# A change to a kernel

A Trainium2 kernel in raw Bass. Each change is traced through the code before it is run; then its result is given, and at the end why.

## The inputs

From the reference program:

~~~python
D_MODEL = 1024
BATCH = 1
SEQ = 512
DEPTH = 1
N_MEM = 256
CONV_CH = D_MODEL
CONV_WIDTH = 31
N_HEADS = 8
HEAD_DIM = D_MODEL // N_HEADS
ATTN_W = N_HEADS * HEAD_DIM
IDX_HEADS = 8
IDX_DIM = 64
TOPK_MAX = 256
Q_BLOCK = 128
X_HEADS = 4
X_HEAD_DIM = 128
X_W = X_HEADS * X_HEAD_DIM
D_FF = 4 * D_MODEL
EPS = 1e-6
IN_SIZES = (CONV_CH, CONV_CH, ATTN_W, ATTN_W, ATTN_W, IDX_HEADS * IDX_DIM, IDX_DIM, IDX_HEADS, D_MODEL, D_MODEL)
IN_WIDTH = sum(IN_SIZES)
ML_HEADS = 4
ML_QK = 64
ML_V = 128
ML_CONV = 4
ML_CHUNK = 64
MLA_HEADS = 8
MLA_NOPE = 64
MLA_ROPE = 32
MLA_V = 64
MLA_Q_RANK = 256
MLA_KV_RANK = 128
ROPE_THETA = 10000.0
D_FF_2 = 4 * D_MODEL
ML_WIDTH = ML_HEADS * ML_V
MLA_WIDTH = MLA_HEADS * MLA_V
MIX_WIDTH = ML_WIDTH + MLA_WIDTH
QK_COLS = 2 * ML_HEADS * ML_QK
GATE_COLS = 2 * ML_HEADS
IN_WIDTH_2 = QK_COLS + 2 * ML_WIDTH + GATE_COLS + MLA_Q_RANK + MLA_KV_RANK + MLA_ROPE
_drawn_inputs = setup_inputs
def setup_inputs(seed=0):
    out = dict(first_inputs(seed))
    for name, value in second_inputs(seed + 1).items():
        if name != "x":
            out[name + "_2"] = value
    return out
def setup_inputs(seed=0):
    import zlib
    import numpy as np
    out = dict(_drawn_inputs(seed))
    spreads = {}
    factors = {'norm_mix_g': 3.359,
     'b_gate': 8.0,
     'conv_ln_g': 5.128,
     'conv_ln_b': 5.342,
     'norm_x_g': 8.0,
     'norm_mem_g': 8.0,
     'conv_b_2': 15.195,
     'q_norm_2': 7.379,
     'kv_norm_2': 2.695,
     'norm_ffn_g': 4.187,
     'ml_head_norm_2': 7.511}
    for name, (base, spread) in spreads.items():
        noise = np.random.default_rng([zlib.crc32(name.encode()), seed]).standard_normal(out[name].shape)
        drawn = base * np.exp(spread * noise) if base else spread * noise
        out[name] = jnp.asarray(drawn.astype(out[name].dtype))
    for name, factor in factors.items():
        out[name] = (out[name] * factor).astype(out[name].dtype)
    return out
~~~

## The kernel

This version passes the check below. Parts that the changes do not touch are left out, as marked.

~~~python
from contextlib import ExitStack
import numpy as np
import concourse.bass as bass
from concourse import mybir
ALU = mybir.AluOpType
ACT = mybir.ActivationFunctionType
AX = mybir.AxisListType
F32 = mybir.dt.float32
F32R = mybir.dt.float32r
I32 = mybir.dt.int32
P = 128
D = 1024
KB = D // P
T = 512
TB = T // P
# ... lines 16 to 44 left out
CH = {}
_n = 0
for _name, _count in STAGES:
    CH[_name] = _n
# ... lines 49 to 53 left out
O = {}
_n = 0
for _name, _count in OUTS:
    O[_name] = _n
# ... lines 58 to 74 left out
    _n += _count
NCOLS = _n
CONSTS = [("ident", P), ("ones", P), ("bias", T), ("maskT", P), ("misc", 8)]
CON = {}
_n = 0
for _name, _count in CONSTS:
    CON[_name] = _n
    _n += _count
NCONST = _n
EPS_COL, INV_COL, SIGN_COL, ONE_COL = 0, 1, 2, 3
TWO_PI = float(2 * np.pi)
PI_SAFE = float(np.nextafter(np.float32(np.pi), np.float32(0)))
PI_HI = 6.28125
PI_MID = float(np.float32(np.floor((TWO_PI - PI_HI) * 2.0 ** 21) / 2.0 ** 21))
PI_LO = float(np.float32(TWO_PI - PI_HI - PI_MID))
ROUND = 12582912.0
SEMAPHORES = """
angles centred cn_hi_done cn_ready cn_scaled conv_done convact_ready cq_squared f_hi f_ready f_sq floors_done
gains_ready gate_step gated gates_done gates_late gates_turned gcols_done hg_hi hg_ready ki_split kr_moved
kv_keys_done kv_odd kv_values_done late_landed ln_added ln_hi ln_inv ln_root ln_scaled ln_silu ln_squared ln_sum
logits_ready mean2 mem_added mem_scaled mem_squared mix_added mix_hi mix_ready ml_conv ml_decay ml_den ml_diag
ml_floor ml_gated ml_hi ml_inv ml_mrow ml_ones ml_out ml_ready ml_root ml_s ml_sT ml_saved ml_scaled ml_sq
ml_turned ml_var norm2 o_gated o_hi o_ready o_scaled o_turned ox_first pT_copied pT_ready p_inv p_ready p_scaled
pad_zeroed post_added post_first post_scaled post_summed pv_done q_moved q_roped q_zeroed qi_split qk_pad
qk_rows_zeroed qk_silu relu_ready res_sq res_sqg rope_done rope_q rope_step row_step rows_done rstd_ready
rt_cols rt_done rt_turned s_masked s_ready scales_ready score_added sines spread_done squares
squares_added ssq_added ssqg_added start_hi start_ready start_scaled stat_ready stat_root tap_done topk_done
topk_step uq_out vm_rows wi_copied wi_turned x2_done x2_gained y_pool y_scaled y_written half_done half_rooted half_sums part_sq part_ssq
"""
ML_EVERY, ML_START = 7, 3
ML_END = ML_EVERY * (ML_HEADS - 1) + ML_START + 13
BESIDE = [3, 3, 2, 4, 4, 4, 4, 3, 3, 2, 0, 2, 2, 2, 1, 1, 2, 1, 2, 1, 1, 1, 2, 1, 2, 1, 1, 1]
BESIDE_DONE = {2: 0, 4: 1, 6: 2, 9: 3, 15: 4, 21: 5, 27: 6}
BESIDE_BANK = 7
CONV_AT = {0: 0, 5: 1}
SILU_AT = {4: (0, 2), 10: (1, 3)}
KEYS_AT = {0: (1,), 4: (2, 3), 8: (4, 5), 10: (6, 7)}
GATES_AT = 1
EARLY_GATES = 13
# ... lines 114 to 120 stand in the diff
MEM_SUMS_AT = 4
def program(nc, stream, xT, memT, cols_in, consts_in, pos_in, out):
    with ExitStack() as ctx:
        def sem(name):
            return ctx.enter_context(nc.semaphore(name))
        def at(name, shape, offset, dt=F32):
            return nc.alloc_sbuf_tensor_at(name, shape, dt, offset=offset)
        W0, A0, B0, C0 = 2048, 34816, 67584, 101376
        G0, H0, QK0, BIAS0, KX0, TMP0, CON0 = 134144, 166912, 183296, 191488, 199680, 207872, 220160
        w_hi = at("w_hi", [P, RING, 1024], W0, F32R)
        w_raw = at("w_raw", [P, RING, 1024], W0 + 16384)
        w_lo = at("w_lo", [P, RING, 1024], W0 + 16384, F32R)
        a_hi = at("a_hi", [P, KB, T], A0, F32R)
        a_lo = at("a_lo", [P, KB, T], A0 + 16384, F32R)
        b_hi = at("b_hi", [P, KB, T], B0, F32R)
        b_lo = at("b_lo", [P, KB, T], B0 + 17408, F32R)
        c_hi = at("c_hi", [P, KB, T], C0, F32R)
        c_lo = at("c_lo", [P, KB, T], C0 + 16384, F32R)
        conv_in = at("conv_in", [P, KB, PAD + T], B0)
        conv_io = at("conv_io", [P, KB, T], B0 + 17408)
        gate_c = at("gate_c", [P, KB, T], G0)
        gate_a = at("gate_a", [P, KB, T], G0 + 16384)
        res = at("res", [P, KB, T], H0)
        values = at("values", [P, TB, D], H0)
        qT = at("qT", [P, 2, T], QK0)
        kT = at("kT", [P, 2, T], QK0 + 4096)
        rstd = at("rstd", [P, T], QK0)
        ssq = at("ssq", [P, T], QK0 + 2048)
        sq = at("sq", [P, 2, T], QK0 + 4096)
        bias = at("bias", [P, TB, T], BIAS0)
        kxT = at("kxT", [P, XH, M], KX0)
        vx = at("vx", [P, MB, XH * P], KX0 + 4096)
        probs = at("probs", [P, 2, T], TMP0 + 4096)
        probsT = at("probsT", [P, 2, T], TMP0 + 8192)
        cols = at("cols", [P, NCOLS], CON0)
        consts = at("consts", [P, NCONST], CON0 + 1792)
        small0 = CON0 + 1792 + NCONST * 4
        top8 = at("top8", [P, 3, 8], small0)
        wiT = at("wiT", [P, TB, IDX_HEADS], small0 + 96)
# ... lines 160 to 165 stand in the diff
        gcols = at("gcols", [P, 2, TB, ML_HEADS], small0 + 2528)
        fcols = at("fcols", [P, TB, ML_HEADS], small0 + 2656)
        mcol = at("mcol", [P, 4, TB], small0 + 2720)
        ncol = at("ncol", [P, TB], small0 + 2784)
        spread = at("spread", [P, TB, P], TMP0 + 8192)
        x_raw = at("x_raw", [P, KB, T], G0)
        xu_hi = at("xu_hi", [P, KB, T], C0, F32R)
        xu_lo = at("xu_lo", [P, KB, T], C0 + 16384, F32R)
        mem_raw = at("mem_raw", [P, KB, M], G0 + 16384)
        mem_sq = at("mem_sq", [P, KB, M], G0 + 24576)
        mem_hi = at("mem_hi", [P, KB, M], B0 + 17408, F32R)
        mem_lo = at("mem_lo", [P, KB, M], B0 + 25600, F32R)
        mem_rstd = at("mem_rstd", [P, M + MB], TMP0)
        x_sq = at("x_sq", [P, KB, T], B0 + 17408)
        qi_parts = at("qi_parts", [P, IDX_HEADS, T], C0, F32R)
        ki_hi = at("ki_hi", [P, T], C0 + 16384, F32R)
        ki_lo = at("ki_lo", [P, 2, T], C0 + 18432, F32R)
        wi_rows = at("wi_rows", [P, T], C0 + 26624)
        relu = at("relu", [P, 2, T], TMP0)
        score = bias
        ln_rstd = at("ln_rstd", [P, T], small0 + 480)
        ln_sq = at("ln_sq", [P, KB, T], B0)
        qxT = at("qxT", [P, XH, T], G0)
        xo_hi = at("xo_hi", [P, XH, T], C0, F32R)
        xo_lo = at("xo_lo", [P, XH, T], C0 + 16384, F32R)
        ff_t = at("ff_t", [P, 2, T], TMP0)
        ff_f = at("ff_f", [P, 2, T], TMP0 + 4096)
        ssq_g = at("ssq_g", [P, T], TMP0 + 8192)
        sq_g = at("sq_g", [P, T], TMP0 + 10240)
        cq_sq = at("cq_sq", [P, 3, T], TMP0)
        cq_rstd = at("cq_rstd", [P, 2, T], TMP0 + 6144)
        cq = at("cq", [P, 3, T], C0)
        cn_hi = at("cn_hi", [P, 3, T], TMP0, F32R)
        cn_lo = at("cn_lo", [P, 3, T], C0 + 24576, F32R)
        ogate = at("ogate", [P, ML_HEADS, T], C0 + 16384)
        qk_in = at("qk_in", [P, 4, ML_TAPS - 1 + T], G0)
        qk_ml = at("qk_ml", [P, 4, T], G0 + 8256)
        q_ml = [at(f"q_ml{h}", [P, T], o) for h, o in enumerate((G0, G0 + 4128, G0 + 2080, G0 + 6208))]
        v_ml = at("v_ml", [P, TB, ML_HEADS, ML_V + 1], G0 + 16448)
        v_mla = [at(f"v_mla{i}", [P, TB // 2, MLA_HEADS * MLA_V], o) for i, o in enumerate((B0 + 22528, G0 + 24704))]
# ... lines 206 to 208 left out
        ropet = at("ropet", [P, 2, T], G0 + 24704)
        angle = at("angle", [P, 2, T], G0)
        rot = at("rot", [P, 2, T], B0 + 22528)
        krT = at("krT", [P, T], B0 + 26624)
        posi = at("posi", [P, T], G0 + 4096, I32)
# ... lines 214 to 223 left out
        for k, hi, lo in ((4, B0 + 28672, B0 + 30720), (0, B0 + 2048, B0 + 4096), (5, C0 + 26624, C0 + 28672),
                          (6, C0 + 30720, B0 + 10240), (1, G0 + 28800, B0 + 26624)):
# ... lines 226 to 230 left out
        y_out = at("y_out", [P, KB, T], G0)
# ... lines 232 to 238 left out
        eps = con("misc", 1, EPS_COL)
# ... lines 240 to 243 left out
        w_lo_done = sem("w_lo_done")
# ... lines 245 to 253 left out
        sems = {n: sem(n) for n in SEMAPHORES.split()}
# ... lines 255 to 308 left out
        def _(pool):
            nc.gpsimd.memset(conv_in[:, :, 0:PAD], 0.0).then_inc(sems["pad_zeroed"], 1)
            def remainder(c, j):
                pool.wait_ge(w_hi_done, c + 1)
                nc.gpsimd.tensor_tensor(w_lo[:, j, :], w_raw[:, j, :], w_hi[:, j, :].bitcast(F32),
                                        ALU.subtract).then_inc(w_lo_done, 1)
# ... lines 315 to 321 left out
            pool.wait_ge(w_lo_done, CH["CQ"] // RING * RING)
# ... lines 323 to 327 left out
            pool.wait_ge(w_lo_done, CH["OA"])
# ... lines 329 to 381 left out
                    nc.gpsimd.tensor_tensor(y_out[:, j, t], ffy[:, j, t], res[:, j, t], ALU.add
                                            ).then_inc(sems["y_pool"], 1)
        @block.tensor
        def _(pe):
            def mm(o, l, r, start=True, stop=True):
                return nc.tensor.matmul(o, l, r, start=start, stop=stop)
            def three(o, wh, wl, xh, xl, start, stop):
                mm(o, wh, xh, start, False)
                mm(o, wh, xl, False, False)
                return mm(o, wl, xh, False, stop)
            def bank_free(o, first=None):
                if (o if first is None else first) >= DVE_FROM + RING:
                    pe.wait_ge(evac_dve, o - RING + 1 - DVE_FROM)
                elif first is not None or RING <= o <= DVE_FROM:
                    pe.wait_ge(evac_act, o - RING + 1)
            def chunk(c, slot, o, bank, hi, lo, width=T, ready=None, base=0, first=None, ks=range(KB)):
                if ks[0] == 0:
                    pe.wait_ge(w_lo_done, c + 1)
                    if o is not None:
                        bank_free(o, first)
                for k in ks:
                    if ready is not None:
                        pe.wait_ge(ready, base + k + 1)
                    m = three(ps[bank][:, 0:width], w_slot(w_hi, slot, k), w_slot(w_lo, slot, k),
                              hi[:, k, 0:width], lo[:, k, 0:width], k == 0, k == KB - 1)
                if ks[-1] == KB - 1:
                    m.then_inc(chunk_done, 1)
            def stage(name, n, hi, lo, width=T, ready=None, base=0):
                c0, o0 = CH[name], O[name]
                if n <= RING:
                    for j in range(n):
                        chunk(c0 + j, (c0 + j) % RING, o0 + j, (o0 + j) % RING, hi, lo, width,
                              ready if j == 0 else None, base)
                    return
                with pe.Fori(0, n // RING) as i:
                    for j in range(RING):
                        chunk(RING * i + c0 + j, (c0 + j) % RING, RING * i + (o0 + j), (o0 + j) % RING,
                              hi, lo, width, ready if j == 0 else None, base, first=o0 + j)
# ... lines 420 to 429 stand in the diff
                            k = 2 * t + kk
                            if ready is not None and b == 0:
                                pe.wait_ge(ready, base + k + 1)
                            o = ps[(o0 + b) % RING][:, :]
                            xh, xl = hi[:, k, b * P:(b + 1) * P], lo[:, k, b * P:(b + 1) * P]
                            wh, wl = w_slot(w_hi, slot, kk, T), w_slot(w_lo, slot, kk, T)
                            mm(o, xh, wh, k == 0, False)
                            mm(o, xh, wl, False, False)
                            m = mm(o, xl, wh, False, k == KB - 1)
                        if t == RING - 1 and b < blocks - 1:
                            m.then_inc(sems["rows_done"], 1)
                    m.then_inc(chunk_done, 1)
            def stat(n, bank, parts, width=T):
                for k, (s, v, part) in enumerate(parts):
                    if s is not None:
                        pe.wait_ge(s, v)
                    m = mm(ps[bank][:, 0:width], ones, part, k == 0, k == len(parts) - 1)
                m.then_inc(sems["stat_ready"], 1)
            def token_scales(squares, src, n, part=None, last=None):
                if part in (None, 0):
                    pe.wait_ge(*squares)
                    if last is not None:
                        pe.wait_ge(*last[0])
                    for tb in range(TB):
                        b = slice(tb * P, (tb + 1) * P)
                        m = mm(ps[STAT][:, tb:tb + 1], src[:, b], ones[:, 0:1], True, last is None)
                        if last is not None:
                            m = mm(ps[STAT][:, tb:tb + 1], last[1][:, b], ones[:, 0:1], False, True)
                    m.then_inc(sems["stat_ready"], 1)
                if part in (None, 1):
                    pe.wait_ge(sems["spread_done"], n)
                    for tb in range(TB):
                        m = mm(ps[5][:, tb * P:(tb + 1) * P], ones, spread[:, tb, :])
                    m.then_inc(sems["scales_ready"], 1)
            def attend(G0, n_heads, score, value, hook=None):
                n_units = 4 * n_heads
                def scores(n):
                    U, G, qb = 4 * G0 + n, G0 + n // 4, n % 4
                    if U >= 2:
                        pe.wait_ge(sems["p_ready"], U - 1)
                    score(G, qb, ps[4 + U % 2][:, 0:keys_of(G, qb)]).then_inc(sems["s_ready"], 1)
                def turn(n):
                    U, G, qb = 4 * G0 + n, G0 + n // 4, n % 4
                    pe.wait_ge(sems["p_scaled"], U + 1)
                    if U >= 2:
                        pe.wait_ge(sems["pT_copied"], U - 1)
                    for kb in range(keys_of(G, qb) // P):
                        r = slice(kb * P, (kb + 1) * P)
                        m = nc.tensor.transpose(turned_bank(U)[:, r], probs[:, U % 2, r], ident)
                    m.then_inc(sems["pT_ready"], 1)
                def values_out(n):
                    U, G, qb = 4 * G0 + n, G0 + n // 4, n % 4
                    pe.wait_ge(sems["pT_copied"], U + 1)
                    if qb == 0 and G > 0:
                        pe.wait_ge(sems["o_ready"], G)
                    nk = keys_of(G, qb) // P
                    for kb in range(nk):
                        m = mm(out_of(G)[0][:, qb * P:(qb + 1) * P], value(G, kb),
                               probsT[:, U % 2, kb * P:(kb + 1) * P], kb == 0, kb == nk - 1)
                    m.then_inc(sems["pv_done"], 1)
                scores(0)
                scores(1)
                for n in range(n_units):
                    if n + 2 < n_units:
                        scores(n + 2)
                    if hook is not None:
                        hook(n)
                    turn(n)
                    if n >= 1:
# ... lines 499 to 506 stand in the diff
                return beside
            def first_values():
                pe.wait_ge(w_hi_done, 1)
                for kk in range(2):
                    w = slice(kk * T, (kk + 1) * T)
                    pe.wait_ge(sems["start_hi"], kk + 1)
                    for b in range(TB):
                        mm(ps[b][:, :], xu_hi[:, kk, b * P:(b + 1) * P], w_hi[:, 0, w], kk == 0, False)
                pe.wait_ge(w_lo_done, 1)
                for kk in range(2):
                    w = slice(kk * T, (kk + 1) * T)
                    for b in range(TB):
                        mm(ps[b][:, :], xu_hi[:, kk, b * P:(b + 1) * P], w_lo[:, 0, w], False, False)
                for kk in range(2):
                    w = slice(kk * T, (kk + 1) * T)
                    pe.wait_ge(sems["start_ready"], kk + 1)
                    for b in range(TB):
# ... lines 524 to 531 stand in the diff
                    for tb in range(TB):
                        m = nc.tensor.transpose(ps[5][:, tb * IDX_HEADS:(tb + 1) * IDX_HEADS],
                                                wi_rows[0:IDX_HEADS, tb * P:(tb + 1) * P],
                                                ident[0:IDX_HEADS, 0:IDX_HEADS])
                    m.then_inc(sems["wi_turned"], 1)
                    pe.wait_ge(sems["ki_split"], 4)
                elif j == 2:
                    pe.wait_ge(evac_act, O["KI"] + 1)
                c, o = CH["QI"] + j, O["QI"] + j
                chunk(c, c % RING, o, o % RING, a_hi, a_lo)
            def mem_sums():
                pe.wait_ge(sems["mem_added"], 3)
                pe.wait_ge(sems["stat_root"], 1)
                mm(ps[4][:, 0:M], ones, mem_sq[:, 0, :])
                for b in range(MB):
                    m = mm(ps[4][:, M + b:M + b + 1], mem_sq[:, 0, b * P:(b + 1) * P], ones[:, 0:1])
                m.then_inc(sems["stat_ready"], 1)
            def mem_keys(j, part):
                c, o = CH["MK"] + j, O["MK"] + j
                ks = (range(0, 3), range(3, 6), range(6, 8))[part]
                chunk(c, c % RING, o, o % RING, mem_hi, mem_lo, M, sems["start_ready"] if j == 0 else None, 2 * KB,
                      ks=ks)
            def mem_values(t, b):
                c, o = CH["MV"] + t, O["MV"] + b
                if b == 0:
                    pe.wait_ge(w_lo_done, c + 1)
                if t == 0:
                    bank_free(o)
                for kk in range(2):
                    k = 2 * t + kk
                    xh, xl = mem_hi[:, k, b * P:(b + 1) * P], mem_lo[:, k, b * P:(b + 1) * P]
                    wh, wl = w_slot(w_hi, c % RING, kk, T), w_slot(w_lo, c % RING, kk, T)
                    mm(ps[o % RING][:, :], xh, wh, k == 0, False)
                    mm(ps[o % RING][:, :], xh, wl, False, False)
                    m = mm(ps[o % RING][:, :], xl, wh, False, k == KB - 1)
                if t == RING - 1 and b < MB - 1:
                    m.then_inc(sems["rows_done"], 1)
                elif b == MB - 1:
                    m.then_inc(chunk_done, 1)
# ... lines 571 to 639 left out
            for j in range(XH):
                c = CH["OX"] + j
                pe.wait_ge(w_lo_done, c + 1)
# ... lines 643 to 654 left out
            def feed_forward(name, s, hset, norm, upto=2 * KB):
                c0, o0 = CH[name], O[name]
                def ff_chunk(g, j, ready=None, base=0, ks=range(KB)):
                    hi, lo = (a_hi, a_lo) if j < KB else (b_hi, b_lo)
                    chunk(g * 16 + (c0 + j), (c0 + j) % RING, g * 16 + (o0 + j), (o0 + j) % RING, hi, lo, T,
                          ready, base, first=o0 + j, ks=ks)
# ... lines 661 to 693 left out
            for t in range(2):
                c = CH["UQ"] + t
                pe.wait_ge(w_lo_done, c + 1)
# ... lines 697 to 709 left out
            pe.wait_ge(w_lo_done, c + 1)
# ... lines 711 to 733 left out
            def values_step(tb, k):
                c, o = CH["VM"] + k // 2, O["VM"] + tb
                if tb == 0 and k % 2 == 0:
                    pe.wait_ge(w_lo_done, c + 1)
# ... lines 738 to 754 left out
            def beside(n):
                for u in range(sum(BESIDE[:n]), sum(BESIDE[:n + 1])):
                    if u < TB * KB:
                        values_step(u // KB, u % KB)
                    else:
                        gate_step(u // KB - TB, u % KB)
# ... lines 761 to 791 left out
            def ml_hook(n):
                if n == GATES_AT:
                    turn_gates()
                beside(n)
# ... lines 796 to 850 left out
            def wo_step(j, i):
                c, o, k = CH["WO"] + j, O["WO"] + j, order[i]
                if i == 0:
                    pe.wait_ge(w_lo_done, c + 1)
# ... lines 855 to 881 left out
            def end_part(n, ks=range(KB)):
                j, a, b = PARTS[n]
                c, o = CHUNKS - KB + j, O["FF2"] + 56 + n
                if ks[0] == 0:
                    if a == 0:
                        pe.wait_ge(w_lo_done, c + 1)
# ... lines 888 to 922 left out
        def _(act):
# ... lines 924 to 930 left out
            def round_to(c):
                while rounded[0] <= min(c + AHEAD, CHUNKS - 1):
                    n = rounded[0]
                    round_chunk(n, n % RING, n // RING + 1)
                    rounded[0] += 1
            def root(n, dst, bank, scale, width=T, sums=None):
                if sums is None:
# ... lines 938 to 940 left out
                A.activation(dst, ps[bank][:, 0:width], ACT.Sqrt, bias=eps, scale=scale).then_inc(sems["stat_root"], 1)
            def empty(c, o, dst, rows=slice(0, P), width=T, row_block=None):
                if row_block is None:
# ... lines 944 to 947 left out
            def attend(G0, n_heads, hook=None, after=None):
                n_units = 4 * n_heads
                def exps(n):
                    U, G, qb = 4 * G0 + n, G0 + n // 4, n % 4
# ... lines 952 to 954 left out
                    r = slice(0, keys_of(G, qb))
                    A.activation(probs[:, U % 2, r], ps[4 + U % 2][:, r], ACT.Exp, bias=negmax[:, U % 2:U % 2 + 1],
                                 scale=-1.0, accum_out=rowsum[:, U % 2:U % 2 + 1]).then_inc(sems["p_ready"], 1)
                def turned(n):
                    U, G, qb = 4 * G0 + n, G0 + n // 4, n % 4
                    act.wait_ge(sems["pT_ready"], U + 1)
                    if U >= 2:
                        act.wait_ge(sems["pv_done"], U - 1)
                    r = slice(0, keys_of(G, qb))
                    A.copy(probsT[:, U % 2, r], turned_bank(U)[:, r]).then_inc(sems["pT_copied"], 1)
                def out_hi(G):
                    o, hi, _ = out_of(G)
                    act.wait_ge(sems["pv_done"], 4 * (G + 1))
                    A.copy(hi, o).then_inc(sems["o_hi"], 1)
                exps(0)
                exps(1)
                for n in range(n_units):
                    if hook is not None:
                        hook(n)
                    turned(n)
                    if n + 2 < n_units:
                        exps(n + 2)
                    if n % 4 == 0 and n >= 4:
                        out_hi(G0 + n // 4 - 1)
                    if after is not None:
                        after(n)
                out_hi(G0 + n_heads - 1)
            act.dma_start(cols[:, :], cols_in).then_inc(cols_landed, 16)
            round_to(-AHEAD)
            act.wait_ge(cols_landed, 16)
            for i in range(RING):
                act.wait_ge(x_landed[i], 16)
                for k in (2 * i, 2 * i + 1):
                    A.activation(xu_hi[:, k, :], x_raw[:, k, :], ACT.Copy, scale=col("norm_mix_g", k)
                                 ).then_inc(sems["start_hi"], 1)
                if i < RING - 1:
                    round_to(i + 1 - AHEAD)
                for k in (2 * i, 2 * i + 1):
# ... lines 993 to 1000 stand in the diff
                        act.wait_ge(sems["rows_done"], half * (TB - 1) + b + 1)
                    else:
                        act.wait_ge(chunk_done, CH["V"] + 4 * half + 4)
                    if half == 0 and b == 0:
                        act.wait_ge(sems["rstd_ready"], 1)
                    A.activation(values[:, b, half * T:(half + 1) * T], ps[(O["V"] + 4 * half + b) % RING][:, :], ACT.Copy,
                                 scale=ncol[:, b:b + 1]).then_inc(evac_act, 1)
            values_out(0)
            round_to(CH["V"] + 4)
            for k in range(KB):
                act.wait_ge(sems["start_scaled"], k + 1)
                A.copy(a_hi[:, k, :], x_raw[:, k, :]).then_inc(sems["start_hi"], 1)
                if k == 3:
                    round_to(CH["V"] + 5)
            act.wait_ge(mem_landed, 16)
            for k in range(KB):
                A.activation(mem_hi[:, k, :], mem_raw[:, k, :], ACT.Copy, scale=col("norm_mem_g", k)
                             ).then_inc(sems["start_hi"], 1)
                if k == 3:
                    round_to(CH["V"] + 6)
            round_to(CH["V"] + 7)
            values_out(1)
            low, high = slice(0, IDX_DIM), slice(IDX_DIM, 2 * IDX_DIM)
            round_to(CH["KI"])
            act.wait_ge(chunk_done, CH["KI"] + 1)
            bank = ps[O["KI"] % RING]
            A.copy(ki_hi[low, :], bank[low, :])
            A.copy(ki_hi[high, :], bank[low, :])
            A.mul(wi_rows[0:IDX_HEADS, :], bank[IDX_DIM:IDX_DIM + IDX_HEADS, :],
                  float(IDX_HEADS) ** -0.5).then_inc(evac_act, 1)
            for j in range(4):
                round_to(CH["QI"] + j)
                act.wait_ge(chunk_done, CH["QI"] + j + 1)
                bank = ps[(O["QI"] + j) % RING]
                A.copy(qi_parts[low, 2 * j, :], bank[low, :])
                A.copy(qi_parts[high, 2 * j + 1, :], bank[high, :]).then_inc(evac_act, 1)
            for n in range(3 * IDX_HEADS):
                qb = 1 + n // IDX_HEADS
# ... lines 1039 to 1041 left out
                A.activation(relu[:, n % 2, 0:(qb + 1) * P], ps[6 + n % 2][:, 0:(qb + 1) * P], ACT.Relu,
                             scale=float(IDX_DIM) ** -0.5).then_inc(sems["relu_ready"], 1)
                if n % 3 == 0:
                    i = n // 3 - 1
                    if 0 <= i < 4:
                        empty(CH["MK"] + i, O["MK"] + i, kxT[:, i, :], width=M)
                if n % 3 == 2:
                    round_to(CH["MK"] + n // 3)
            for b in range(MB):
                empty(CH["MV"] + 3, O["MV"] + b, vx[:, b, :], row_block=2 * (TB - 1) if b < MB - 1 else None)
            act.wait_ge(sems["score_added"], 3 * IDX_HEADS)
            root(1, mem_rstd[:, :], 4, 1.0 / D, M + MB)
            for j in range(16):
                c, o = CH["C"] + j, O["C"] + j
                round_to(c)
                act.wait_ge(chunk_done, c + 1)
                if j % 2 == 0:
                    A.activation(conv_io[:, j // 2, :], ps[o % RING][:, :], ACT.Sigmoid).then_inc(evac_act, 1)
                else:
                    A.copy(conv_in[:, j // 2, PAD:PAD + T], ps[o % RING][:, :]).then_inc(evac_act, 1)
            for j in range(EARLY_GATES):
                c, o = CH["G"] + j, O["G"] + j
                round_to(c)
                act.wait_ge(chunk_done, c + 1)
                gate = (gate_c if j < KB else gate_a)[:, j % KB, :]
                A.activation(gate, ps[o % RING][:, :], ACT.Sigmoid, bias=col("b_gate", j)).then_inc(evac_act, 1)
            def empty_qk(n):
                c = CH["ATT"] + n
                round_to(c)
                act.wait_ge(chunk_done, c + 1)
                if n >= 2 * HEADS:
                    j = EARLY_GATES + n - 2 * HEADS
                    A.activation(gate_a[:, j - KB, :], ps[n % 2][:, :], ACT.Identity, bias=col("b_gate", j)
                                 ).then_inc(evac_act, 1)
                    return
                dst = (qT if n % 2 == 0 else kT)[:, (n // 2) % 2, :]
                A.copy(dst, ps[n % 2][:, :]).then_inc(evac_act, 1)
            def dsa_hook(n):
                if n >= 3 and n % 2 == 1:
# ... lines 1081 to 1086 stand in the diff
            round_to(CH["AO"])
            act.wait_ge(evac_act, DVE_FROM)
            for j in range(EARLY_GATES - KB, KB):
                A.activation(gate_a[:, j, :], gate_a[:, j, :], ACT.Sigmoid).then_inc(sems["gates_late"], 1)
            for k in range(KB):
                act.wait_ge(sems["centred"], k + 1)
                A.activation(ln_sq[:, k, :], conv_io[:, k, :], ACT.Square).then_inc(sems["ln_squared"], 1)
                if k == 4:
                    round_to(CH["AO"] + 1)
            round_to(CH["AO"] + 2)
            act.wait_ge(sems["ln_sum"], 2)
            A.activation(ln_rstd[:, :], ps[STAT][:, :], ACT.Sqrt, bias=eps, scale=1.0 / D).then_inc(sems["ln_root"], 1)
            round_to(CH["AO"] + 3)
            def round_conv(k):
                act.wait_ge(sems["ln_silu"], k + 1)
                A.copy(b_hi[:, k, :], conv_io[:, k, :]).then_inc(sems["ln_hi"], 1)
            for k in range(KB):
                act.wait_ge(sems["ln_scaled"], k + 1)
                A.activation(conv_io[:, k, :], conv_io[:, k, :], ACT.Silu, bias=col("conv_ln_b", k)
                             ).then_inc(sems["ln_silu"], 1)
                if k >= 1:
                    round_conv(k - 1)
                if k == 2:
                    round_to(CH["AO"] + 4)
                if k == 6:
                    round_to(CH["AO"] + 5)
            round_conv(KB - 1)
            round_to(CH["AO"] + KB - 1)
            for j in range(KB):
                round_to(CH["CO"] + j)
                act.wait_ge(sems["mix_added"], j + 1)
                A.copy(a_hi[:, j, :], gate_c[:, j, :]).then_inc(sems["mix_hi"], 1)
            def residual(e, hset, i, gain, dst_hi, done, src=None, gain_g=None):
                src = res if src is None else src
                act.wait_ge(*done)
                if dst_hi is not None:
                    A.activation(dst_hi[:, i, :], src[:, i, :], ACT.Copy, scale=gain).then_inc(sems["hg_hi"], 1)
                if e == 4 and i >= 2:
                    act.wait_ge(sems["post_summed"], i - 1)
# ... lines 1126 to 1128 left out
                if gain_g is not None:
# ... lines 1130 to 1146 left out
            def ff_group(name, s, g, last=None, beside=None, upto=2 * KB):
                c0, o0 = CH[name], O[name]
                for j in range(upto):
                    if beside is not None:
                        beside(j)
                    n = g * 16 + (c0 + j)
                    if not isinstance(n, int):
                        m = c0 + j + AHEAD
# ... lines 1155 to 1166 left out
                    elif last is not None:
                        last(j - KB, g * 16 + (o0 + j))
            def feed_forward(name, s, last, beside=None, upto=2 * KB):
                ff_group(name, s, 0, beside=beside)
# ... lines 1171 to 1189 left out
            A.activation(sq[:, 0, :], sq[:, 0, :], ACT.Sqrt, bias=eps).then_inc(sems["stat_root"], 1)
# ... lines 1191 to 1208 left out
            A.activation(gt[g4, 2, :], gt[g4, 2, :], ACT.Exp, scale=-1.0).then_inc(sems["gate_step"], 1)
# ... lines 1210 to 1238 left out
            def ml_step(h, st):
# ... lines 1240 to 1246 left out
                if 2 <= st < 2 + TB:
# ... lines 1248 to 1253 left out
                    m = A.activation(decay[:, u % 2, 0:P], negm_diag[:, jb, :], ACT.Exp, bias=g)
                    if jb < TB - 1:
                        m = A.activation(decay[:, u % 2, P:T - jb * P], mrow[:, (jb + 1) * P:T], ACT.Exp,
# ... lines 1257 to 1273 left out
            def ml_hook(n):
# ... lines 1275 to 1277 left out
                if n == GATES_AT + 1:
                    act.wait_ge(sems["gcols_done"], 1)
                    A.activation(fcols[:, :, :], gcols[:, 1, :, :], ACT.Exp, scale=-1.0).then_inc(sems["floors_done"], 1)
# ... lines 1281 to 1296 left out
            def latent_exps(n):
# ... lines 1298 to 1301 left out
                A.activation(probs[:, n % 2, r], ps[4 + n % 2][:, r], ACT.Exp, bias=negmax[:, n % 2:n % 2 + 1],
# ... lines 1303 to 1348 left out
            def end_root(h):
                c = slice(2 * h, 2 * h + 2)
                act.wait_ge(sems["half_sums"], h + 1)
                A.activation(ncol[:, c], ps[(STAT, 6)[h]][:, c], ACT.Sqrt, bias=eps, scale=1.0 / D
# ... lines 1353 to 1362 left out
        def _(dve):
            V = nc.vector
            def ps_of(o):
                return ps[o % RING][:, :]
            def inverse(n, t):
                dve.wait_ge(sems["stat_root"], n + 1)
                V.reciprocal(t, t).then_inc(sems["rstd_ready"], 1)
                dve.wait_ge(sems["rstd_ready"], n + 1)
            def spread_columns(c, dst, done):
                for tb in range(TB):
                    m = V.tensor_scalar(dst[:, tb, :], ident, c[:, tb:tb + 1], None, ALU.mult)
                m.then_inc(done, 1)
            def token_scales(n, count):
                inverse(n, ncol[:, :])
                spread_columns(ncol, spread, sems["spread_done"])
                dve.wait_ge(sems["scales_ready"], count)
            def out_lo(G):
                o, hi, lo = out_of(G)
                dve.wait_ge(sems["o_hi"], G + 1)
                V.tensor_tensor(lo, o, hi.bitcast(F32), ALU.subtract).then_inc(sems["o_ready"], 1)
            def attend(G0, n_heads, hook=None):
                n_units = 4 * n_heads
                def mask(n):
                    U, G, qb = 4 * G0 + n, G0 + n // 4, n % 4
                    b = U % 2
                    dve.wait_ge(sems["s_ready"], U + 1)
                    if U >= 2:
                        dve.wait_ge(sems["p_ready"], U - 1)
                    r = slice(0, keys_of(G, qb))
                    o = ps[4 + b][:, r]
                    V.tensor_tensor_reduce(o, o, bias_of(G, qb), -scale_of(G), -TAKEN,
                                           ALU.add, ALU.min, negmax[:, b:b + 1]).then_inc(sems["s_masked"], 1)
                def normalise(n):
                    U, G, qb = 4 * G0 + n, G0 + n // 4, n % 4
                    b = U % 2
                    dve.wait_ge(sems["p_ready"], U + 1)
                    p = probs[:, b, 0:keys_of(G, qb)]
                    V.reciprocal(rowinv[:, b:b + 1], rowsum[:, b:b + 1]).then_inc(sems["p_inv"], 1)
                    dve.wait_ge(sems["p_inv"], U + 1)
                    V.tensor_scalar(p, p, rowinv[:, b:b + 1], None, ALU.mult).then_inc(sems["p_scaled"], 1)
                mask(0)
# ... lines 1404 to 1415 stand in the diff
                V.tensor_tensor(a_lo[:, k, :], x_raw[:, k, :], a_hi[:, k, :].bitcast(F32), ALU.subtract
                                ).then_inc(sems["start_ready"], 1)
            def add_start(k):
                dve.wait_ge(sems["squares"], k + 1)
                if k >= 2:
                    dve.wait_ge(sems["squares_added"], k - 1)
                V.tensor_tensor(x_sq[:, 0, :], x_sq[:, 0, :], x_sq[:, k, :], ALU.add).then_inc(sems["squares_added"], 1)
            dve.wait_ge(cols_landed, 16)
            V.tensor_tensor(g2g[:, :], col("norm_final_g", 0, KB), col("norm_pre_mix_2", 0, KB), ALU.mult
                            ).then_inc(sems["gains_ready"], 1)
            for k in range(KB):
                dve.wait_ge(sems["start_hi"], k + 1)
                V.scalar_tensor_tensor(out=xu_lo[:, k, :], in0=x_raw[:, k, :], scalar=col("norm_mix_g", k),
                                       in1=xu_hi[:, k, :].bitcast(F32), op0=ALU.mult, op1=ALU.subtract
                                       ).then_inc(sems["start_ready"], 1)
                if k >= 3 and k % 2 == 1:
                    for i in range(max(k - 3, 1), k - 1):
                        add_start(i)
            for i in range(KB - 2, KB):
                add_start(i)
            dve.wait_ge(consts_landed, 16)
            token_scales(0, 1)
            for k in range(KB):
                V.scalar_tensor_tensor(out=x_raw[:, k, :], in0=x_raw[:, k, :], scalar=col("norm_mix_g", k),
                                       in1=ps[5][:, :], op0=ALU.mult, op1=ALU.mult).then_inc(sems["start_scaled"], 1)
                if k >= 1:
                    split_x(k - 1)
            split_x(KB - 1)
            for k in range(KB):
                dve.wait_ge(sems["start_hi"], 2 * KB + k + 1)
                V.scalar_tensor_tensor(out=mem_lo[:, k, :], in0=mem_raw[:, k, :], scalar=col("norm_mem_g", k),
                                       in1=mem_hi[:, k, :].bitcast(F32), op0=ALU.mult, op1=ALU.subtract
                                       ).then_inc(sems["start_ready"], 1)
            low, high = slice(0, IDX_DIM), slice(IDX_DIM, 2 * IDX_DIM)
            def split_queries(j):
                dve.wait_ge(evac_act, O["QI"] + j + 1)
                bank = ps_of(O["QI"] + j)
                for n, (own, other) in enumerate(((low, high), (high, low))):
                    V.tensor_tensor(qi_parts[other, 2 * j + n, :], bank[own, :],
# ... lines 1455 to 1537 left out
            def tap(j, k, acc, start=None, out=None):
                u, w = conv_in[:, j, k:k + T], col("conv_w", j * TAPS + k)
                out = acc if out is None else out
# ... lines 1541 to 1543 left out
                else:
                    dve.wait_ge(sems["tap_done"], latest[j])
                    m = V.scalar_tensor_tensor(out=out, in0=u, scalar=w, in1=acc if start is None else start,
# ... lines 1547 to 1564 left out
            assert len(late) == sum(LATE_TAPS)
# ... lines 1566 to 1571 left out
            def ln_add(k, src):
                dve.wait_ge(sems["ln_added"], k - 1 + (KB - 1) * (src is ln_sq))
                V.tensor_tensor(ln_rstd[:, :], src[:, 0, :] if k == 1 else ln_rstd[:, :], src[:, k, :], ALU.add
                                ).then_inc(sems["ln_added"], 1)
            def dsa_hook(n):
                for i in range(sum(LATE_TAPS[:n]), sum(LATE_TAPS[:n + 1])):
# ... lines 1578 to 1680 left out
            def ff_group(name, s, g, dst, last=None, beside=None, upto=2 * KB):
                c0, o0 = CH[name], O[name]
                for j in range(upto):
                    if beside is not None:
                        beside(j)
                    dve.wait_ge(chunk_done, g * 16 + (c0 + j + 1))
# ... lines 1687 to 1698 left out
                    else:
# ... lines 1700 to 1705 left out
                        if last is not None:
                            last(i)
            def feed_forward(name, s, dst, last, beside=None, upto=2 * KB):
                ff_group(name, s, 0, dst, beside=beside)
# ... lines 1710 to 1906 left out
            def ml_hook(n):
# ... lines 1908 to 1911 left out
                for first, pair in CONV_AT.items():
                    if first <= n < first + ML_TAPS:
                        qk_tap(pair, n - first)
                    if n == first + ML_TAPS - 1:
# ... lines 1916 to 2059 left out
def _stream(i):
    w1, w2 = i["w_in"][0], i["w_in_2"][0]
    kv, chunks = i["wx_kv"][0], []
    def blocks(w, n, c0=0):
        chunks.extend(_block(w, slice(c0 + P * j, c0 + P * (j + 1))) for j in range(n))
    def rows(w, c0):
        chunks.extend(_block(w[2 * P * t:2 * P * (t + 1)], slice(c0, c0 + T)) for t in range(4))
# ... lines 2067 to 2182 left out
~~~

## The check

Each version is built for the chip and then run in the instruction-level simulator with its race detector on. The run must end, and the outputs must be finite and agree with the reference within bounds. A version can fail by a data race, a semaphore race, a deadlock, NaN or inf, wrong values, a read of memory that it has not written, or a refusal by the build. The simulator fills memory that was never written with NaN and refuses most reads of bytes that still belong to an earlier tile. The race detector takes semaphore waits and drains, with what follows from them, as order. Queue order serves between TensorE's matmuls and transposes, except in the row-tile case below; on another engine it does not order a compute instruction's write after an earlier compute instruction's read, whatever the distance. It also counts as data races, when nothing orders them, two engines on one PSUM bank and 32-partition quadrant, reads included; two matmuls from different row tiles of one tiling mode into one bank and quadrant; and two Pool instructions in which different Q7 cores both read or both write the same 16 partitions, the cores being counted from each operand's start partition. A wait on an engine's compute instruction covers its earlier compute instructions. Most reads of SBUF or PSUM bytes last written under another tensor's name are refused, padding included.

## Change 1, to the kernel above

~~~diff
--- before.py
+++ after.py
@@ -114,7 +114,7 @@
 CONV_LATE = 2
 CONV_EARLY = KB - CONV_LATE
 SHARED_TAPS = 21
-LATE_TAPS = [3] * 8 + [2] * 24
+LATE_TAPS = [0, 2] + [3] * 10 + [2] * 20
 LN_ADD_AT = {4: 1, 8: 2, 12: 3, 16: 4, 20: 5, 24: 6, 31: 7}
 LN_VAR_AFTER = 2
 MEM_SCALE_AT = 26
@@ -160,6 +160,7 @@
         rowmax = at("rowmax", [P, 2], small0 + 224)
         negmax = at("negmax", [P, 2], small0 + 256)
         rowsum = at("rowsum", [P, 2], small0 + 288)
+        table_first = at("table_first", [P, 1], small0 + 304)
         rowinv = at("rowinv", [P, 4], small0 + 320)
         g2g = at("g2g", [P, KB], small0 + 352)
         rtcol = at("rtcol", [P, TB], small0 + 448)
@@ -420,10 +421,11 @@
             def token_major(c0, o0, blocks, hi, lo, ready=None, base=0, beside=None, first=0):
                 for t in range(first, RING):
                     slot = (c0 + t) % RING
-                    if beside is not None:
-                        beside(t)
-                    pe.wait_ge(w_lo_done, c0 + t + 1)
                     for b in range(blocks):
+                        if beside is not None:
+                            beside(t, b)
+                        if b == 0:
+                            pe.wait_ge(w_lo_done, c0 + t + 1)
                         if t == 0:
                             bank_free(o0 + b)
                         for kk in range(2):
@@ -499,8 +501,8 @@
                         values_out(n - 1)
                 values_out(n_units - 1)
             def x_scales(part, when):
-                def beside(t):
-                    if t == when:
+                def beside(t, b):
+                    if (t, b) == when:
                         if part == 0:
                             pe.wait_ge(consts_landed, 16)
                         token_scales((sems["squares_added"], KB - 1), x_sq[:, 0, :], 1, part)
@@ -524,8 +526,8 @@
                         m = mm(ps[b][:, :], xu_lo[:, kk, b * P:(b + 1) * P], w_hi[:, 0, w], False, False)
                 m.then_inc(chunk_done, 1)
             first_values()
-            token_major(CH["V"], O["V"], TB, xu_hi, xu_lo, sems["start_ready"], 0, x_scales(0, 3), first=1)
-            token_major(CH["V"] + 4, O["V"] + 4, TB, xu_hi, xu_lo, beside=x_scales(1, 0))
+            token_major(CH["V"], O["V"], TB, xu_hi, xu_lo, sems["start_ready"], 0, x_scales(0, (3, 2)), first=1)
+            token_major(CH["V"] + 4, O["V"] + 4, TB, xu_hi, xu_lo, beside=x_scales(1, (0, 0)))
             stage("KI", 1, a_hi, a_lo, T, sems["start_ready"], KB)
             for j in range(4):
                 if j == 3:
@@ -993,8 +995,8 @@
                     A.activation(x_sq[:, k, :], x_raw[:, k, :], ACT.Square).then_inc(sems["squares"], 1)
             round_to(CH["V"] + 1)
             act.wait_ge(consts_landed, 16)
+            round_to(CH["V"] + 2)
             root(0, ncol[:, :], STAT, 1.0 / D, TB)
-            round_to(CH["V"] + 2)
             def values_out(half):
                 for b in range(TB):
                     if b < TB - 1:
@@ -1081,6 +1083,8 @@
                     empty_qk(4 + (n - 2) // 2)
             for n in range(4):
                 empty_qk(n)
+                if n == 2:
+                    A.activation(table_first[:, :], eps, ACT.Exp)
             attend(DSA_G, HEADS, dsa_hook)
             act.wait_ge(sems["pv_done"], 4 * X_G)
             act.dma_start(res[:, :, :], xT).then_inc(x_again, 16)
@@ -1404,12 +1408,12 @@
                 mask(1)
                 for n in range(n_units):
                     normalise(n)
+                    if n % 4 == 1 and n >= 5:
+                        out_lo(G0 + n // 4 - 1)
                     if n + 2 < n_units:
                         mask(n + 2)
                     if hook is not None:
                         hook(n)
-                    if n % 4 == 0 and n >= 4:
-                        out_lo(G0 + n // 4 - 1)
                 out_lo(G0 + n_heads - 1)
             def split_x(k):
                 dve.wait_ge(sems["start_hi"], KB + k + 1)
~~~

### Trace

1. Hunks in order.
- Hunk 1: `LATE_TAPS` becomes `[0, 2] + [3] * 10 + [2] * 20`. It touches the Vector tap schedule and `tap_done`, with `LN_ADD_AT` beside it.
- Hunk 2: a new 4-byte column `table_first` at `small0 + 304`.
- Hunk 3: `token_major` calls `beside(t, b)` inside the block loop and does the `w_lo_done` wait at `b == 0`.
- Hunk 4: `x_scales` compares `(t, b) == when`.
- Hunk 5: the callers pass `(3, 2)` and `(0, 0)`. Bank `STAT`, `ps[5]`, `stat_ready` and `spread_done` are involved.
- Hunk 6: on ScalarE, `round_to(CH["V"] + 2)` goes before `root(0, ...)`.
- Hunk 7: `A.activation(table_first[:, :], eps, ACT.Exp)` after `empty_qk(2)`.
- Hunk 8: in Vector `attend`, `out_lo` moves from the end of trips 4, 8, ... to just after `normalise` of trips 5, 9, ... It touches `o_hi`, `o_ready` and the output bank.

2. Hunk 1, counts. The old list is 8·3 + 24·2 = 72 over 32 trips; the new one is 0 + 2 + 30 + 40 = 72 over 32 trips. So `assert len(late) == sum(LATE_TAPS)` still holds.
Sums through trip n, old against new: n=0 is 3/0, n=1 is 6/2, n=4 is 15/11, n=8 is 26/23, n=10 is 30/29, n=11 is 32/32. From 11 on they agree (n=24 is 58/58, n=31 is 72/72).

3. Does an `ln_add` meet a channel whose taps are now late? `LN_ADD_AT` has k=3 at 12 up to k=7 at 31, all where the sums agree. Only k=1 at trip 4 and k=2 at trip 8 see fewer taps.
These read channels 0 to 2, while `CONV_EARLY` is 6. The late list holds 72 = 2·31 + 10 taps: two whole channels and what `SHARED_TAPS = 21` leaves of a third. The line that builds `late` is left out; channels 0 to 2 would have to be in it for trouble, and the constants point to the last channels.
Is the read ordered behind earlier tap writes? `normalise(4)` runs before `hook(4)` and does `dve.wait_ge(sems["p_inv"], U + 1)`. That wait covers every earlier Vector instruction, the early taps included. Trip 0 with `range(0, 0)` simply issues nothing.

4. Hunk 2, bytes. `rowsum` is 2·4 = 8 bytes at 288, ending at 296. `table_first` is 304 to 308, and `rowinv` starts at 320. No named bytes overlap.
Every other printed offset near it is a multiple of 32, and 304 is a multiple of 16 only. Could a 32-byte footprint matter? A footprint of 304 to 336 would cover `rowinv`, and one of `rowsum` would cover 304.
The only write of `table_first` is before `attend(DSA_G, ...)`. Later, `rowsum[:, U % 2]` is written by `accum_out` before `V.reciprocal(rowinv[:, b:b + 1], rowsum[:, b:b + 1])`, which also writes `rowinv` before the multiply reads it. So each of these reads follows a write under its own name.
The Trainium skill requires an operand start at a multiple of its element size, and 304 satisfies this for fp32. Whether the allocator asks for 32 bytes is not shown.

5. Hunk 7, the instruction. Its input `eps` is a `[P, 1]` SBUF column of `consts`, and ScalarE already passed `act.wait_ge(consts_landed, 16)`. Nothing reads or rewrites `table_first`, so no semaphore is owed. It does not increment `evac_act`, so the `empty_qk` counts stay. The Exp set may differ from that of the neighbouring copies, but the Trainium skill (ScalarE: Activation LUTs) says a load is placed before any activation that needs one, and copy is in every set.

6. Hunks 3 to 5, trips. `RING` is 4 (the ring tensors take 16384 bytes at 4096 per slot). First call, `first=1`: t=1, 2, 3 with b=0 to 3. At t=3: b=0 waits `w_lo_done` 4, blocks 0 and 1 finish and increment `rows_done`, then `(3, 2)` matches and part 0 runs once. Second call: `(0, 0)` matches before the `w_lo_done` wait, the old position. A match is never missed and never doubled.
Another caller of `token_major` with a one-argument `beside` would break; the printed ones all go through `x_scales`.

7. Do the statistics disturb open groups? V's groups are in banks 0 to 3 and 2 and 3 are still open at `(3, 2)`. `first_mm` clears bits only in its own 2 KiB bank, as the Trainium skill (PSUM) states. `STAT` has its number in an omitted line, but at the old place, the start of t=3, all four groups were open as well, so its separation from 0 to 3 was already needed.

8. Can PE and ScalarE now wait in a ring? `root` waits for `stat_ready`, which now needs `w_lo_done` 4, hence chunk 3 rounded. The start loop does `round_to(i + 1 - AHEAD)` for i=0, 1, 2, which rounds chunks 1, 2, 3 whatever `AHEAD` is; chunk 0 comes from `round_to(-AHEAD)`. So chunk 3 is rounded before `root`, and Pool's remainder needs only `w_hi_done`.
The moved `round_to(CH["V"] + 2)` rounds up to chunk 2 + `AHEAD`. Chunk n reuses the slot of n−4, so even chunk 6 would need only chunk 2, done at the end of t=2, before `(3, 2)`. The rounding wait itself is omitted, but no such reuse depends on `stat_ready`.
Downstream, `root`, then `inverse`, then `spread_done` lead to `(0, 0)` of the second call, as they did. `values_out(0)` waits `rows_done` 1, already incremented.

9. `x_sq` lifetime. PE reads `x_sq[:, 0, :]` later than before; `mem_hi` overlays it at B0 + 17408. ScalarE writes `mem_hi` after `root`'s statistic wait, which covers that read.

10. Hunk 8, which heads. For 32 units: n=5 gives head 0, n=9 head 1, n=29 head 6, and the tail gives head 7. For 16 units: 5, 9, 13, then the tail. Each head is once and in order, so `o_ready` counts stay.

11. Hunk 8, waits. The Vector order was `mask(6)`, `hook(4)`, `out_lo(0)`, `normalise(5)`; now `normalise(5)` is before `out_lo(0)`. Does `normalise(5)` need `o_ready` 1? It waits `p_ready` 6, from `exps(5)`, which ScalarE issues at its n=3, before `out_hi(0)` at n=4. `out_lo(0)` already implied it.
PE at n=5: `scores(7)` needs `p_ready` 6, `turn(5)` needs `p_scaled` 6, `values_out(4)` needs `o_ready` 1. `out_lo` waits `o_hi`, which needs `pv_done` 4 from `values_out(3)` at PE's n=4, and ScalarE's `exps(6)`, which needs `mask(6)`, still ahead of it. `mask(7)` needs `scores(7)`, issued before `values_out(4)`. The last boundary, n=29, repeats this with 24 added. No cycle.

12. Bank and buffer order for `out_lo`. It reads the output bank after `o_hi`, and PE rewrites it only after `if qb == 0 and G > 0: pe.wait_ge(sems["o_ready"], G)`. ScalarE's read ended at `o_hi`. The moved read stays inside the same two fences.

13. Weighing. No printed line gives a race, a cycle or a wrong count. The riskiest new access is the write of `table_first` between `rowsum` and `rowinv`; it is closed by each of those being written under its own name before its read. Residual doubts are the 16-byte placement, an unseen `token_major` caller and the omitted order of `late`. The forecast is that the version passes.

Verdict before the run: it passes the check (chance of passing: 85 in 100).

### Result

The version was refused by the build.

~~~text
AssertionError: SBUF tensor table_first_81 offset=225872 not aligned to 32
  line 2183, in kernel: program(nc, *args, out)
  line 163, in program: table_first = at("table_first", [P, 1], small0 + 304)
  line 127, in at: return nc.alloc_sbuf_tensor_at(name, shape, dt, offset=offset)
~~~

## Trying a fix

Step 4 named the place and left it open: `small0 + 304` is the message's 225872, 225568 plus 304, 16 past a multiple of 32, so line 163 is refused. A repair must supply an aligned start or a column inside `rowsum`, whose bytes from 296 are spare.

~~~diff
--- before.py
+++ after.py
@@ -160,6 +160,5 @@
         rowmax = at("rowmax", [P, 2], small0 + 224)
         negmax = at("negmax", [P, 2], small0 + 256)
-        rowsum = at("rowsum", [P, 2], small0 + 288)
-        table_first = at("table_first", [P, 1], small0 + 304)
+        rowsum = at("rowsum", [P, 3], small0 + 288)
         rowinv = at("rowinv", [P, 4], small0 + 320)
         g2g = at("g2g", [P, KB], small0 + 352)
@@ -1085,5 +1084,5 @@
                 empty_qk(n)
                 if n == 2:
-                    A.activation(table_first[:, :], eps, ACT.Exp)
+                    A.activation(rowsum[:, 2:3], eps, ACT.Exp)
             attend(DSA_G, HEADS, dsa_hook)
             act.wait_ge(sems["pv_done"], 4 * X_G)
~~~

`rowsum` keeps its start at 288, a multiple of 32, and its three columns end at 300, before `rowinv` at 320. The early Exp stays and writes a column that no printed line reads. A left-out line that takes the whole of `rowsum` would meet a third column, which is unlikely. The refusal came before the schedule was checked, so a fault in the moved `out_lo` or the left-out tap order may still show. Chance of passing: 85 in 100.

The patched version passed the check.

The run confirms that the build accepts the third column of `rowsum` and that the whole version passes the check, though the patched version was not run on a chip. It does not prove any hunk alone. That no left-out line takes the whole of `rowsum` was a guess. The sentence that a repair must supply an aligned start or a column inside `rowsum` was too narrow: a spare column of another tensor with an aligned start would also satisfy the assertion. The patch cures the fault and keeps the early Exp, giving up only the separate tensor name; no printed line shows another place to mend.

## Why change 1 failed

The deciding rule is the builder's: a tensor placed by `nc.alloc_sbuf_tensor_at`, called as on line 127, must start at a multiple of 32 bytes, and the assertion states it. Before the change the printed tensors after `small0` all kept to multiples of 32, so the rule never showed.

On a chip. The build refuses this version, so no program exists and nothing reaches a chip.

The trace in hindsight. Step 4 noted "Every other printed offset near it is a multiple of 32, and 304 is a multiple of 16 only", then asked whether footprints overlap. It closed on element alignment, the rule for an instruction's operand, as if that were also the rule for placing a tensor, and kept "Whether the allocator asks for 32 bytes is not shown" as a doubt.

The printed code pointed the other way. `rowmax` at 224, `negmax` at 256 and `rowsum` at 288 held 8 bytes each yet stood 32 apart, and `wiT` at 96, `ln_rstd` at 480, `gcols` at 2528, `fcols` at 2656, `mcol` at 2720 and `ncol` at 2784 are all multiples of 32. Step 4 never worked out `small0`, so it had no absolute address to test.

Step 13 listed the "16-byte placement" as a doubt, but its forecast of a pass was wrong. Step 3 leaned on a guess about which channels are late. The remaining hunks all stand in the patched version.

To carry over. When a change adds a tensor through `nc.alloc_sbuf_tensor_at`, compute its absolute offset and its remainder modulo 32. Small tensors all spaced 32 bytes apart suggest a placement rule that element alignment does not cover.
